# A change to a kernel

A Trainium2 kernel in raw Bass. Each change is traced through the code before it is run; then its result is given, and at the end why.

## The inputs

From the reference program:

~~~python
D_MODEL = 2048
BATCH = 1
SEQ = 256
DEPTH = 1
MEM_LEN = 256
A_HEADS = 6
A_HEAD_DIM = 128
A_KV_RANK = 256
IDX_HEADS = 16
IDX_DIM = 64
TOPK_MAX = 256
Q_BLOCK = 128
B_HEADS = 12
B_KV_HEADS = 2
B_HEAD_DIM = 64
WINDOW = 128
BAND_BLOCK = 128
C_HEADS = 4
C_HEAD_DIM = 128
NUM_BUCKETS = 32
MAX_DISTANCE = 128
EPS = 1e-6
A_WIDTH = A_HEADS * A_HEAD_DIM
B_WIDTH = B_HEADS * B_HEAD_DIM
B_KV_WIDTH = B_KV_HEADS * B_HEAD_DIM
C_WIDTH = C_HEADS * C_HEAD_DIM
N_BRANCH = 3
IN_SIZES = (A_WIDTH, A_KV_RANK, IDX_HEADS * IDX_DIM, IDX_DIM, IDX_HEADS, A_WIDTH,
            B_WIDTH, B_KV_WIDTH, B_KV_WIDTH, B_WIDTH,
            C_WIDTH, C_WIDTH,
            N_BRANCH * D_MODEL)
IN_COLS = sum(IN_SIZES)
N_META = 16
POOL_WIDTH = D_MODEL // 2
POOL_WINDOWS = (2, 4, 8, 16)
N_POOL_GROUPS = len(POOL_WINDOWS)
POOL_GROUP_DIM = POOL_WIDTH // N_POOL_GROUPS
CONV_WIDTH = D_MODEL // 2
CONV_KERNEL = 31
D_FF = 4 * D_MODEL
IN_COLS_2 = POOL_WIDTH + 2 * CONV_WIDTH + 2 * D_MODEL
def setup_inputs(seed=0):
    out = dict(first_inputs(seed))
    for name, value in second_inputs(seed + 1).items():
        if name != "x":
            out[name + "_2"] = value
    return out
def setup_inputs(seed=0):
    import zlib
    import numpy as np
    out = dict(_drawn_inputs(seed))
    spreads = {}
    factors = {'norm_g': 2.907,
     'kv_norm_g': 8.0,
     'idx_k_ln_g': 4.277,
     'idx_k_ln_b': 7.786,
     'q_norm_a': 8.0,
     'k_norm_a': 8.0,
     'q_norm_b': 8.0,
     'k_norm_b': 8.0,
     'sinks_b': 200.0,
     'mem_norm_g': 8.0,
     'q_norm_c': 8.0,
     'k_norm_c': 8.0,
     'gate_bias': 8.0,
     'b_dw_2': 200.0,
     'conv_ln_b_2': 200.0,
     'meta_2': 6.211,
     'g_pre_mix_2': 8.0,
     'pool_scale_2': 8.0,
     'conv_ln_g_2': 64.0,
     'g_post_mix_2': 8.0,
     'g_pre_mlp_2': 8.0,
     'g_post_mlp_2': 8.0}
    for name, (base, spread) in spreads.items():
        noise = np.random.default_rng([zlib.crc32(name.encode()), seed]).standard_normal(out[name].shape)
        drawn = base * np.exp(spread * noise) if base else spread * noise
        out[name] = __import__('jax').numpy.asarray(drawn.astype(out[name].dtype))
    for name, factor in factors.items():
        out[name] = (out[name] * factor).astype(out[name].dtype)
    return out
~~~

## The kernel

This version passes the check below. Parts that the changes do not touch are left out, as marked.

~~~python
import math
from contextlib import ExitStack
import numpy as np
import concourse.bass as bass
from concourse import mybir
F32 = mybir.dt.float32
F32R = mybir.dt.float32r
ALU = mybir.AluOpType
ACT = mybir.ActivationFunctionType
AX = mybir.AxisListType.X
P = 128
D = 2048
KT = D // P
# ... lines 14 to 30 left out
ROW = 512
SLAB = 4
STAGES = 8
COPIES = 16
PAIRS = 4
# ... lines 36 to 111 left out
def build(nc, A, out):
    ctx = ExitStack()
    with ctx:
# ... lines 115 to 120 left out
        stage = at("stage", 0, [P, STAGES, SLAB, GROUP])
        w_high = at("w_high", 32, [P, PAIRS, SLAB, GROUP], F32R)
        w_low = at("w_low", 48, [P, PAIRS, SLAB, GROUP], F32R)
        stage_rows = at("stage_rows", 0, [P, STAGES, 2, ROW])
        high_rows = at("high_rows", 32, [P, PAIRS, 2, ROW], F32R)
        low_rows = at("low_rows", 48, [P, PAIRS, 2, ROW], F32R)
# ... lines 127 to 136 left out
        Z = 85
# ... lines 138 to 141 left out
        mem_t = at("mem_t", Z + 64, [P, KT, T])
# ... lines 143 to 198 left out
        first_high = at("first_high", Z + 98, [P, 3, 2, ROW], F32R)
# ... lines 200 to 223 left out
        landed = [sem(f"landed{s}") for s in range(STAGES)]
        issued, high_done, split_done, used, acc_free = sem("issued"), sem("high_done"), sem("split_done"), sem("used"), sem("acc_free")
        act_link, dve_link, pool_link = sem("act_link"), sem("dve_link"), sem("pool_link")
        S = {}
        def s(name):
            if name not in S:
                S[name] = sem(name)
            return S[name]
        starts = bucket_starts()
        A = {n: (v[0] if v.shape[0] == 1 else v) for n, v in A.items()}
# ... lines 234 to 245 left out
        INDEX_AT = {"early": {21: 0, 22: 2, 25: 4, 26: 6, 29: 8, 30: 10}, "late": {0: 12, 1: 14}}
# ... lines 247 to 252 left out
        def unit_table(stage):
            return {name: {at[stage]: UNITS[first + i] for i, at in enumerate(places)} for name, (first, places) in PLACES.items()}
# ... lines 255 to 294 left out
        class Tokens:
            def __init__(self, pair, first):
                self.pair, self.first = pair, first
            def __getitem__(self, at):
                _, k, half, cols = at
                return self.pair[:, k, half, self.first + cols.start:self.first + cols.stop]
# ... lines 301 to 304 left out
        order = [
            ("mem_kv", Job(1, [by_rows(A["w_mem_kv"], c * ROW, [2] * 8, mem_pair, ("pair_ready", 0)) for c in range(2)], 1, in_turns=8)),
# ... lines 307 to 313 left out
        for w, b, slabs, before in (("w_up_a", 0, 3, 0), ("w_up_c", 2, 2, 3), ("w_up_b", 1, 3, 5)):
# ... lines 315 to 342 left out
        def load_slab(sp, job, i, u, idx):
# ... lines 344 to 346 left out
            slot = n_static % STAGES
            sp.wait_ge(split_done, n + 1)
            sp.sem_inc(issued, 1)
            rows = slice((p.row0 + k) * P, (p.row0 + k + kt) * P)
            src = p.w[rows, bass.ds(p.col0 + step * p.stride, p.cols)] if p.stride else p.w[POOL_ORDER[step], :, :]
            sp.dma_start((stage_rows if p.by_rows else stage)[:, slot, 0:kt, 0:p.cols], src.rearrange("(k p) n -> p k n", p=P)).then_inc(landed[slot], 16)
        def round_high(act, job, i, u, idx):
            n, n_static = job.slab(i, u, idx)
            p, _, k, kt, _ = job.pieces[idx]
            slot, pr = n_static % STAGES, n_static % PAIRS
            act.wait_ge(landed[slot], 16 * (n_static // STAGES + 1) + i * (16 * (job.unroll * job.S // STAGES)))
            if job is jobs["w_up_first"] and idx < 3:
                act.activation(first_high[:, idx], stage_rows[:, slot], ACT.Copy).then_inc(high_done, 1)
                return
            act.wait_ge(used, n + 1)
            src, high = (stage_rows, high_rows) if p.by_rows else (stage, w_high)
            act.activation(high[:, pr, 0:kt, 0:p.cols], src[:, slot, 0:kt, 0:p.cols], ACT.Copy).then_inc(high_done, 1)
        def subtract_low(dve, job, i, u, idx):
            n, n_static = job.slab(i, u, idx)
            p, _, k, kt, _ = job.pieces[idx]
            slot, pr = n_static % STAGES, n_static % PAIRS
            dve.wait_ge(high_done, n + 1)
            if job is jobs["w_up_first"] and idx < 3:
                dve.tensor_tensor(first_low[:, idx], stage_rows[:, slot], first_high[:, idx].bitcast(F32), ALU.subtract).then_inc(split_done, 1)
                return
            src, high, low = (stage_rows, high_rows, low_rows) if p.by_rows else (stage, w_high, w_low)
            dve.tensor_tensor(low[:, pr, 0:kt, 0:p.cols], src[:, slot, 0:kt, 0:p.cols],
                              high[:, pr, 0:kt, 0:p.cols].bitcast(F32), ALU.subtract).then_inc(split_done, 1)
# ... lines 375 to 404 left out
        def by_tile(pe, job, i, u, between):
            pieces = list(enumerate(job.pieces))[-job.by_tile:]
            for t in range(2):
                for idx, (p, part, k0, kt, _) in pieces:
# ... lines 409 to 411 left out
                    if t == 0:
# ... lines 413 to 415 left out
                        pe.wait_ge(split_done, STAGES + n + 1)
                    bk = acc[:, 2 * bank + t, 0:p.cols]
                    for k in range(kt):
                        final = k0 + k == sum(p.slabs) - 1
                        high, low = high_rows[:, pr, k, 0:p.cols], low_rows[:, pr, k, 0:p.cols]
# ... lines 421 to 429 left out
                    mm.then_inc(s("tile0_done"), 1)
        def first_by_tile(pe, job, between):
            g, bank, _ = job.group(0, 0, 0)
            pe.wait_ge(acc_free, g + 1)
            for t in range(2):
                for idx in range(4):
                    n, n_static = job.slab(0, 0, idx)
                    p, _, k0, kt, _ = job.pieces[idx]
                    if t == 0:
                        pe.wait_ge(split_done, STAGES + n + 1)
                        pe.wait_ge(s("tile0_ready"), idx + 1)
                    else:
                        pe.wait_ge(s("pair_ready"), 24 + idx + 1)
                    bk = acc[:, 2 * bank + t, 0:p.cols]
                    high_src, low_src = (first_high[:, idx], first_low[:, idx]) if idx < 3 else (high_rows[:, n_static % PAIRS], low_rows[:, n_static % PAIRS])
                    for k in range(kt):
                        x_high, x_low = (p.rows[:, k0 + k, half, t * P:(t + 1) * P] for half in range(2))
                        pe.matmul(bk, x_high, high_src[:, k, :], start=k0 + k == 0, stop=False)
                        pe.matmul(bk, x_high, low_src[:, k, :], start=False, stop=False)
                        mm = pe.matmul(bk, x_low, high_src[:, k, :], start=False, stop=False)
                    if t == 1:
                        mm.then_inc(used, 1)
                    between(t, idx)
        def multiply(pe, job, i, u, beside=None, between=None, first_slab=None):
            for idx, (p, part, k0, kt, last) in enumerate(job.pieces):
                if job.by_tile and i * job.unroll + u == job.steps - 1 and idx >= job.S - job.by_tile:
                    if idx == job.S - job.by_tile:
                        by_tile(pe, job, i, u, between)
                    continue
                if job is jobs["w_up_first"] and idx < 4:
                    if idx == 0:
                        first_by_tile(pe, job, between)
                    continue
                n, n_static = job.slab(i, u, idx)
                g, bank, _ = job.group(i, u, part)
# ... lines 465 to 471 stand in the diff
                if not by_k:
# ... lines 473 to 479 stand in the diff
                        bk = acc[:, 2 * bank + t, 0:p.cols]
                        x_high, x_low = (p.rows[:, k0 + k, half, t * P:(t + 1) * P] for half in range(2))
                        pe.matmul(bk, x_high, high, start=first, stop=False)
                        pe.matmul(bk, x_high, low, start=False, stop=False)
                        mm = pe.matmul(bk, x_low, high, start=False, stop=final)
                for j in range(0 if p.rows else p.cols // P):
                    bk = acc[:, 2 * bank + j, :]
                    def tile(w, k):
                        return w[:, pr, k, j * P:(j + 1) * P]
                    if p.width:
                        for k in range(kt):
                            first, final = k0 + k == 0, last and k == kt - 1
                            a, b = p.rhs(k0 + k if p.stride else 2 * POOL_ORDER[u] + k)
                            dst = bk[:, 0:p.width]
                            pe.matmul(dst, tile(w_high, k), b, start=first, stop=False)
                            pe.matmul(dst, tile(w_low, k), a, start=False, stop=False)
                            mm = pe.matmul(dst, tile(w_high, k), a, start=False, stop=final)
                        continue
                    opened, ks = k0 == 0, range(kt)
                    if opened:
                        pe.matmul(bk, tile(w_high, 0), p.rhs(0)[0], start=True, stop=False, skip_group_check=True)
                    for k in ks:
                        pe.matmul(bk[:, 0:T], tile(w_low, k), p.rhs(k0 + k)[1], start=False, stop=False, skip_group_check=True)
                    for k in ks[1 if opened else 0:]:
                        mm = pe.matmul(bk, tile(w_high, k), p.rhs(k0 + k)[0], start=False, stop=last and k == kt - 1, skip_group_check=True)
                mm.then_inc(used, 1)
                if beside:
                    beside((i * job.unroll + u) * job.S + idx)
        def group_done(eng, job, i, u, part=0):
            g, bank, last = job.group(i, u, part)
            eng.wait_ge(used, PAIRS + last + 1)
            return acc[:, 2 * bank:2 * bank + 2, :], g
        def folded(name, group):
            return 2 + jobs[name].group0 + group + 1
        def fold(dve, dst, banks):
            return dve.tensor_reduce(dst, banks.rearrange("p j (h t) -> p j t h", h=2), AX, ALU.add)
        block = ctx.enter_context(nc.Block())
        @block.sync
        def _(sp):
            def other_params():
                sp.dma_start(params[:, N0:PARAMS], A["params"][:, N0:PARAMS]).then_inc(s("params_in"), 16)
                sp.dma_start(relT[:], A["rel_bias_t"]).then_inc(s("params_in"), 16)
                sp.dma_start(sinks, A["sinks_b"].partition_broadcast(P)).then_inc(s("sinks_in"), 16)
            x_of_rows = A["x"][0] if A["x"].shape[0] == 1 else A["x"]
            for name in names:
                job = jobs[name]
                if name == "mem_kv":
# ... lines 527 to 535 stand in the diff
                        for c, lo, hi in MEM_AFTER.get(n, ()):
                            sp.dma_start(mem_t[:, lo:hi, :], A["mem_t"][:, lo:hi, :]).then_inc(s(f"mem_in{c}"), 16)
                        if n in X_AFTER:
                            for c in X_AFTER[n]:
                                cols = slice(c * 512, (c + 1) * 512)
                                sp.dma_start(x_in[:, :, cols], xr[:, cols].rearrange("(t p) d -> p t d", p=P)).then_inc(s("x_in"), 16)
                        if n == 9:
                            other_params()
                    sp.wait_ge(s("pair_ready"), 8)
                    sp.dma_start(mem_in[:], A["mem"].rearrange("(t p) d -> p t d", p=P)).then_inc(s("mem_rows_in"), 16)
                    continue
                repeat(sp, job.steps, job.unroll, lambda i, u: [load_slab(sp, job, i, u, idx) for idx in range(job.S)])
            for e in range(8):
                t, r = e // 4, e % 4
                sp.wait_ge(s("rows_ready"), e + 1)
                sp.dma_start(out[0, t * P:(t + 1) * P, r * ROW:(r + 1) * ROW], y_rows[:, t, r * ROW:(r + 1) * ROW]).then_inc(s("stored"), 16)
            sp.wait_ge(s("stored"), 16 * 8)
        @block.gpsimd
        def _(pool):
            link = Chain(pool, pool_link)
            link(pool.memset(ones[:], 1.0))
            pool.sem_inc(s("consts"), 1)
            link(pool.memset(ident[:], 0.0))
            link(pool.affine_select(out=ident[:], in_=ident[:], compare_op=ALU.not_equal, fill=1.0, base=0,
                                    pattern=[[-1, P]], channel_multiplier=1))
            pool.sem_inc(s("consts"), 1)
            link(pool.memset(halves[:], 0.0))
            link(pool.memset(halves[0:64, 0:1], 1.0))
            link(pool.memset(halves[64:128, 1:2], 1.0))
            link(pool.memset(zrow[:], 0.0))
            pool.sem_inc(s("consts"), 1)
            pool.wait_ge(s("bias_rows"), 1)
            link(pool.memset(brow[:, T:3 * P], NEG))
            band = brow[:, 0:T - WINDOW]
            link(pool.affine_select(out=band, in_=band, compare_op=ALU.is_ge, fill=NEG, base=A_HEADS - 1,
                                    pattern=[[0, T - WINDOW]], channel_multiplier=-1))
            pool.dma_start(bias_dram.ap(), brow[:, 0:3 * P].unsqueeze(1).to_broadcast([NB, COPIES, 3 * P])).then_inc(s("bias_out"), 16)
            pool.wait_ge(s("bias_out"), 16)
            for r in range(P // COPIES):
                first = r * COPIES
                pool.wait_ge(used, PAIRS + jobs["early"].slab0 + READ_AT + 2 * r)
                pool.dma_start(toep[first:first + COPIES, :, :],
                               bass.AP(bias_dram, P - 1 - first, [[3 * P - 1, COPIES], [3 * P * COPIES, NB], [1, T]])).then_inc(s("toep_in"), 16)
# ... lines 579 to 591 left out
            def gated(first, src, gates, tiles):
                for r in range(tiles // 2):
                    q = first + r
# ... lines 595 to 617 left out
            pool.wait_ge(s("pv_copied"), len(HEADS))
            pool.dma_start(meta_in[:], A["meta_2"]).then_inc(s("meta_in"), 16)
            pool.dma_start(meta_t[:], A["meta_t"]).then_inc(s("meta_in"), 16)
            pool.dma_start(x_rows[:], (A["x"][0] if A["x"].shape[0] == 1 else A["x"]).rearrange("(t p) d -> p t d", p=P)).then_inc(s("x_back"), 16)
            gated(5, late[:, L_BQ:L_BQ + 6, :], L_BGATE, 6)
            for n in (10, 11):
                load_bias(n)
            for g in range(4):
                pool.wait_ge(s("glu_sig"), g + 1)
                v = glu[:, 2 * g:2 * g + 2, TAPS - 1 - META:]
                pool.tensor_tensor(v, v, gate[:, g % 2, :].rearrange("p (a t) -> p a t", a=2), ALU.mult).then_inc(s("glu_done"), 1)
            for q, g in enumerate(POOL_ORDER):
                pool.wait_ge(s("pooled"), q + 1)
                if q:
                    pool.wait_ge(s("d_made"), q)
                src = z_pool[:, 2 * g:2 * g + 2, :]
                reach = 1
                for r in range(g + 1):
                    dst = window[:, r % 2, :].rearrange("p (a t) -> p a t", a=2)
                    link(pool.tensor_tensor(dst[:, :, 2 * reach - 1:TM], src[:, :, 2 * reach - 1:TM], src[:, :, reach - 1:TM - reach], ALU.add))
                    src = dst
                    reach *= 2
                pool.sem_inc(s("windowed"), 1)
            pool.wait_ge(used, PAIRS + jobs["conv_out"].slab0)
            pool.dma_start(mix_gain[:], A["g_post_mix_2"].partition_broadcast(P)).then_inc(s("mix_gain_in"), 16)
            pool.dma_start(gain_rows[:], A["g_post_mlp_2"].partition_broadcast(P)).then_inc(s("gain_in"), 16)
            pool.wait_ge(s("gain_in"), 16)
            for e in range(6):
                r, t = e // 2, e % 2
                v = y_rows[:, t, r * ROW:(r + 1) * ROW]
                pool.wait_ge(s("row_squared"), e + 1)
                pool.tensor_tensor(v, v, gain_rows[:, r * ROW:(r + 1) * ROW], ALU.mult).then_inc(s("y_scaled"), 1)
        @block.scalar
        def _(act):
            def rounding(name, body=None, beside=None, at_once=False):
# ... lines 653 to 658 stand in the diff
                act.activation(r, r, ACT.Sqrt).then_inc(s("chain_root"), 1)
            def chain_root(c):
                a, b = CHAINS[c]
                act.wait_ge(s("chain_var"), c + 1)
                act.activation(rs[:, a:b], rs[:, a:b], ACT.Sqrt).then_inc(s("chain_root"), 1)
            def high_unit(pair, gain, q, first):
                act.wait_ge(s("turned_pe"), q + 1)
                for a in range(2):
                    k = 2 * q + a
                    act.activation(pair[:, k, 0, :], aux[:, q % 4, a * T:(a + 1) * T], ACT.Copy, scale=column(gain, k)).then_inc(s("pair_high"), 1)
            def high_mem(k):
                act.activation(mem_pair[:, k, 0, :], mem_t[:, k, :], ACT.Copy, scale=column("mem_norm_g", k)).then_inc(s("pair_high"), 1)
            def high_mem_unit(q):
                if q == 1:
                    act.wait_ge(s("mem_in4"), 16)
                elif q % 2 == 0:
                    act.wait_ge(s(f"mem_in{q // 2}"), 16)
                for k in (2 * q, 2 * q + 1):
                    high_mem(k)
            def row_squares(src, kind, t, done):
                act.activation(junk[:], src[:, t, :], ACT.Square, accum_out=sq[:, RS[kind] + t:RS[kind] + t + 1]).then_inc(s(done), 1)
            act.wait_ge(s("consts"), 1)
            act.activation(rs[:, 0:1], ones[:, 0:1], ACT.Sqrt)
# ... lines 682 to 696 stand in the diff
                for t in range(2):
                    act.activation(dst[:, t, :], banks[:, t, :], ACT.Copy).then_inc(s("mem_rows"), 1)
                act.wait_ge(s("mem_rows"), 2 * step + 2)
                act.sem_inc(acc_free, 1)
            def lead_mem(n):
                if n in MEM_UNIT_AT:
                    high_mem_unit(MEM_UNIT_AT[n])
            def beside_mem(n):
                if n == 7:
                    act.wait_ge(s("x_in"), 64)
                    row_squares(x_in, "x", 0, "input_squared")
                    act.wait_ge(s("input_squared"), 1)
                    row_squares(x_in, "x", 1, "input_squared")
                    chain_root(0)
                if n == 10:
                    act.wait_ge(s("params_in"), 32)
                if n == 14:
                    mem_evacuate(0, mk_rows)
                if 11 <= n < 15:
                    for q in (2 * (n - 11), 2 * (n - 11) + 1):
                        high_unit(hT, "norm_g", q, 8)
                if n == 15:
                    mem_evacuate(1, mv_rows)
            stream(act, round_high, "mem_kv", beside=beside_mem, lead=lead_mem)
            rounding("ikw")
            def square_steps(name, n):
                i = stages(SQUARE_AT[name], n, 0)
                if i is None:
                    return
                kind, r = SQUARED[i]
                if i >= 2:
                    act.wait_ge(s("summed"), i - 1)
                if kind == "ik":
                    act.wait_ge(s("ik_copied"), 1)
                    act.activation(square[:, 0, 0:T], ikn[:], ACT.Square).then_inc(s("squared"), 1)
# ... lines 732 to 751 left out
            def index_steps(name, n):
                first = stages(INDEX_AT[name], n, 0)
                for h in () if first is None else (first, first + 1):
# ... lines 755 to 758 left out
            def head_steps(name, n):
                unit = stages(TURN_AT[name], n, 0)
                if unit is not None:
# ... lines 762 to 771 left out
                    act.activation(dst, turned_banks[:, 0:w], ACT.Copy).then_inc(s("probs_copied"), len(unit))
# ... lines 773 to 788 left out
            def turned_keys(dst, bank, gain, turned, count, done):
                act.wait_ge(s(turned), count)
                act.activation(dst, aux[:, bank, :].rearrange("p (a t) -> p a t", a=2), ACT.Copy, scale=gain).then_inc(s(done), 1)
            def beside_early(n):
# ... lines 793 to 810 left out
                if n == 17:
                    for a in range(2):
                        act.activation(ckv_pair[:, a, 0, :], early[:, E_CKV + a, :], ACT.Copy, scale=column("kv_norm_g", a)).then_inc(s("ckv_high"), 1)
# ... lines 814 to 816 left out
            def kv_body(i, u, part):
# ... lines 818 to 823 left out
                for t in range(2):
                    act.activation(kv_rows[:, t, r * ROW:(r + 1) * ROW], banks[:, t, :], ACT.Copy, scale=rs_col("ckv", t)).then_inc(s("kv_rows"), 1)
                act.wait_ge(s("kv_rows"), 2 * r + 2)
                act.sem_inc(acc_free, 1)
            def bkv_body(i, u, part):
                banks, group = group_done(act, jobs["bkv"], 0, 0)
                act.wait_ge(acc_free, 2 + group)
                for t in range(2):
                    act.activation(bkv[:, t, :], banks[:, t, 0:2 * P], ACT.Copy).then_inc(s("bkv_rows"), 1)
# ... lines 833 to 839 left out
            def beside_late(name):
                def steps(n):
# ... lines 842 to 859 left out
                    if n == 55:
                        act.wait_ge(s("bk_turned"), 1)
                        act.activation(kT_b[:], aux[:, 1, 0:T], ACT.Copy, scale=k_gain[:, 2:3]).then_inc(s("kb_ready"), 1)
# ... lines 863 to 874 left out
            def silu(name, first, steps, gates, rounds, n):
                r = {0: 0, 1: 1, 4: 2}.get(n, rounds)
                if r < rounds:
                    if r == 0:
                        act.wait_ge(s("gate_used"), steps)
                    silu_step(first + r, gates, r)
# ... lines 881 to 894 left out
            def high_turned(pair, q, bank, turned_sem, done):
                act.wait_ge(s(turned_sem), q + 1)
                act.activation(pair[:, 2 * q:2 * q + 2, 0, :], aux[:, bank, :].rearrange("p (a t) -> p a t", a=2), ACT.Copy).then_inc(s(done), 1)
            def high_scaled(pair, q, bank, first_col, gain, turned_sem, done):
                act.wait_ge(s(turned_sem), q + 1)
                for a in range(2):
                    k = 2 * q + a
                    act.activation(pair[:, k, 0, first_col:first_col + T], aux[:, bank, a * T:(a + 1) * T], ACT.Copy,
                                   scale=column(gain, k)).then_inc(s(done), 1)
# ... lines 904 to 957 left out
            def d_high(name, n):
# ... lines 959 to 963 left out
                act.activation(d_pair[:, 2 * g:2 * g + 2, 0, :], tmp[:, q % 2, 0:2 * T].rearrange("p (a t) -> p a t", a=2), ACT.Copy).then_inc(s("d_high"), 1)
# ... lines 965 to 985 left out
            def conv_high(q):
# ... lines 987 to 989 left out
                act.activation(conv_pair[:, 2 * q:2 * q + 2, 0, :], conv[:, 2 * q:2 * q + 2, :], ACT.Copy).then_inc(s("conv_high"), 1)
            def sigmoid_rows(dst, banks, done, count):
                for t in range(2):
                    act.activation(dst[t], banks[:, t, :], ACT.Sigmoid, scale=rs_1[:, t:t + 1]).then_inc(s(done), 1)
                act.wait_ge(s(done), count)
                act.sem_inc(acc_free, 1)
            def gate_b_body(i, u, part):
                r = 4 * i + u
                banks, group = group_done(act, jobs["conv_gates"], i, u, part)
                if part == 1:
                    for a in range(2):
                        k = 2 * POOL_ORDER[r] + a
                        act.activation(y_pair[:, k, 0, :], banks[:, a, 0:T], ACT.Copy, scale=column("pool_scale_2", k)).then_inc(s("y_high"), 1)
# ... lines 1003 to 1036 left out
            def high_tile(q, t):
                for a in range(2):
                    k = 2 * q + a
                    act.activation(u2[:, k, 0, t * P:(t + 1) * P], aux[:, q, (2 * a + t) * P:(2 * a + t + 1) * P], ACT.Copy,
# ... lines 1041 to 1088 left out
                r = 2 * i + u
                for t in range(2):
                    e = 2 * r + t
                    act.wait_ge(s("down"), 24 + e + 1)
                    if e >= 2:
                        act.wait_ge(s("row_squared"), e - 1)
                    act.activation(square[:, e % 2, 0:ROW], y_rows[:, t, r * ROW:(r + 1) * ROW], ACT.Square,
                                   accum_out=row_sums[:, t, r:r + 1]).then_inc(s("row_squared"), 1)
                    if r == 3:
                        act.wait_ge(s("chain_var"), 11 + t)
                        act.activation(out_rs[:, t:t + 1], out_rs[:, t:t + 1], ACT.Sqrt).then_inc(s("chain_root"), 1)
            for q in range(4):
                rounding(f"w_up{q}", beside=beside_up0 if q == 0 else None)
                rounding(f"w_down{q}", last_down if q == 3 else None)
        @block.tensor
        def _(pe):
            def products(name, beside=None, between=None, first=None):
                job = jobs[name]
                if beside:
                    for step in range(job.steps):
                        multiply(pe, job, step // job.unroll, step % job.unroll, beside, between, None if step else first)
                    return
                repeat(pe, job.steps, job.unroll, lambda i, u: multiply(pe, job, i, u))
            def keep_running(count, bank):
                for _ in range(count):
                    pe.transpose(aux[:, bank, P:2 * P], ident[:], ident[:])
            pe.sem_inc(used, PAIRS)
            pe.wait_ge(s("consts"), 2)
            keep_running(5, 2)
            pe.wait_ge(s("consts"), 3)
            def turn_unit(src, q, first):
                if q >= 4:
                    pe.wait_ge(s("pair_ready"), first + q - 3)
                for a in range(2):
                    k = 2 * q + a
                    for t in range(2):
# ... lines 1125 to 1138 stand in the diff
                    if n == 11:
                        pe.wait_ge(s("x_scaled"), 2)
                    for q in (2 * (n - 11), 2 * (n - 11) + 1):
                        turn_unit(x_in, q, 8)
            products("mem_kv", beside_mem, first=first_products)
            products("ikw")
            def sum_steps(name, n):
                for i in SUM_AT[name].get(n, ()):
                    head_sums(i)
            def head_sums(i):
                kind, r = SQUARED[i]
                pe.wait_ge(s("squared"), i + 1)
                if i == 1:
                    pe.wait_ge(s("ik_ready"), 1)
                if i == 5:
                    pe.wait_ge(s("chain_done"), 4)
                base = SUMS[kind]
                for t in range(2):
                    for a in range(1 if kind == "ik" else 2):
                        v = square[:, i % 2, a * T + t * P:a * T + (t + 1) * P]
                        if kind == "ik":
                            mm = pe.matmul(aux[:, 1, base + t:base + t + 1], v[0:IDX_DIM, :], ones[0:IDX_DIM, 0:1], start=True, stop=True)
                        elif kind == "ckv":
                            mm = pe.matmul(aux[:, 1, base + t:base + t + 1], v, ones[:, 0:1], start=(a == 0), stop=(a == 1))
                        elif kind == "bq":
                            c = base + t * B_HEADS + 2 * (2 * r + a)
                            mm = pe.matmul(aux[:, 1, c:c + 2], v, halves[:], start=True, stop=True)
                        else:
                            c = base + t * (A_HEADS if kind == "aq" else C_HEADS) + 2 * r + a
                            mm = pe.matmul(aux[:, 1, c:c + 1], v, ones[:, 0:1], start=True, stop=True)
                mm.then_inc(s("summed"), 1)
            def turn_keys(rows, bank, p, done):
                for a in range(2):
                    h = 2 * p + a
                    for t in range(2):
                        mm = pe.transpose(aux[:, bank, (2 * a + t) * P:(2 * a + t + 1) * P], rows[:, t, h * P:(h + 1) * P], ident[:])
                mm.then_inc(s(done), 1)
            def index_steps(name, n):
                first = stages(INDEX_AT[name], n, 0)
                for h in () if first is None else (first, first + 1):
# ... lines 1179 to 1303 left out
            def turn_rows(rows, q, bank, done):
# ... lines 1305 to 1308 left out
                mm.then_inc(s(done), 1)
# ... lines 1310 to 1398 left out
                products(f"w_up{q}", turn_f if q == 0 else None)
                products(f"w_down{q}", (lambda n: None) if q == 3 else None)
        @block.vector
        def _(dve):
            link = Chain(dve, dve_link)
            dve.sem_inc(split_done, STAGES)
            dve.sem_inc(acc_free, 2)
            def bias_rows(eighth):
                dve.wait_ge(s("consts"), 3)
                for b in range(eighth * BUCKETS // 8, (eighth + 1) * BUCKETS // 8):
                    lo = T - starts[b + 1]
                    hi = T - starts[b]
                    mm = dve.tensor_scalar(brow[:, lo:hi], zrow[:, lo:hi], relT[:, b:b + 1], None, ALU.add)
                if eighth < 7:
                    return
                mm.then_inc(s("bias_rows"), 1)
            def variance_of(r, src, inv_d, eps):
                dve.tensor_scalar(r, src, inv_d, eps, ALU.mult, ALU.add).then_inc(s("chain_var"), 1)
                dve.wait_ge(s("chain_root"), 8)
                link(dve.reciprocal(r, r))
            def chain_var(c, *parts):
                for kind, first, src, inv_d, eps in parts:
                    n = src.shape[-1]
                    link.put(dve.tensor_scalar(rs[:, RS[kind] + first:RS[kind] + first + n], src, inv_d, eps, ALU.mult, ALU.add))
                dve.wait_ge(dve_link, link.n)
                dve.sem_inc(s("chain_var"), 1)
            def chain_inverse(c):
                a, b = CHAINS[c]
                dve.wait_ge(s("chain_root"), c + 1)
                link(dve.reciprocal(rs[:, a:b], rs[:, a:b]))
                dve.sem_inc(s("chain_done"), 1)
            def own_tile(kind, t, n):
                return sq[:, RS[kind] + t * n:RS[kind] + (t + 1) * n]
            def own(kind, n):
                return sq[:, RS[kind]:RS[kind] + n]
# ... lines 1434 to 1440 stand in the diff
                                                      in1=pair[:, k, 0, :].bitcast(F32), op0=ALU.mult, op1=ALU.subtract))
                dve.wait_ge(dve_link, link.n)
                dve.sem_inc(s("pair_ready"), 1)
            def low_mem(k, done):
# ... lines 1445 to 1468 stand in the diff
                job = jobs[name]
                def body(i, u, part):
                    banks, group = group_done(dve, job, i, u)
                    g = i * job.unroll + u
                    dve.wait_ge(acc_free, 2 + group)
                    fold(dve, dst[:, bass.ds(tile0 + g * 2, 2), :], banks).then_inc(acc_free, 1)
                return body
            def lead_mem(n):
                if n in MEM_UNIT_AT:
                    low_mem_unit(MEM_UNIT_AT[n])
            def beside_mem(n):
                if n == 7:
                    dve.wait_ge(s("input_squared"), 2)
                    chain_var(0, ("x", 0, own("x", 2), 1.0 / D, EPS))
                    chain_inverse(0)
                    for t in range(2):
                        dve.tensor_scalar(x_in[:, t, :], x_in[:, t, :], rs_col("x", t), None, ALU.mult).then_inc(s("x_scaled"), 1)
                if n == 9:
                    dve.wait_ge(s("params_in"), 32)
                    for i, (a, b) in enumerate((("q_norm_a", "k_norm_a"), ("q_norm_c", "k_norm_c"), ("q_norm_b", "k_norm_b"))):
                        link(dve.tensor_tensor(k_gain[:, i:i + 1], column(a), column(b), ALU.mult))
                if n == 12:
                    for half in range(2):
                        dve.tensor_scalar(center[:, half * 64:half * 64 + 64], ident[0:64, 0:64], 1.0 / IDX_DIM, None, ALU.subtract).then_inc(s("center"), 1)
                if 11 <= n < 15:
                    for q in (2 * (n - 11), 2 * (n - 11) + 1):
                        low_unit(hT, "norm_g", q, 8)
            stream(dve, subtract_low, "mem_kv", None, link, 0, beside_mem, lead_mem)
            def ikw_body(i, u, part):
                banks, group = group_done(dve, jobs["ikw"], i, u)
                dve.wait_ge(acc_free, 2 + group)
                dve.tensor_reduce(ikw[:], banks[:, 0, :].rearrange("p (h t) -> p t h", h=2), AX, ALU.add).then_inc(acc_free, 1)
            splitting("ikw", ikw_body)
            def scale_heads(rows, width, kind, t, h, total):
                v = rows[:, t, h * width:(h + 1) * width]
                link.put(dve.tensor_scalar(v, v, rs_col(kind, t * total + h), None, ALU.mult))
            def index_steps(name, n):
                first = stages(INDEX_AT[name], n, 0)
                if first == 0:
                    link(dve.memset(score[:], 0.0))
                for h in () if first is None else (first, first + 1):
# ... lines 1510 to 1516 left out
                if first == IDX_HEADS - 2:
# ... lines 1518 to 1599 left out
            def split_step(q, r):
# ... lines 1601 to 1603 left out
                dve.tensor_tensor(o_pair[:, 2 * r:2 * r + 2, 1, :], v, o_pair[:, 2 * r:2 * r + 2, 0, :].bitcast(F32), ALU.subtract).then_inc(s("o_split"), 1)
            def beside_early(n):
# ... lines 1606 to 1647 left out
                if n == 18:
                    dve.wait_ge(s("ckv_high"), 2)
                    for a in range(2):
                        link.put(dve.scalar_tensor_tensor(out=ckv_pair[:, a, 1, :], in0=early[:, E_CKV + a, :], scalar=column("kv_norm_g", a),
                                                          in1=ckv_pair[:, a, 0, :].bitcast(F32), op0=ALU.mult, op1=ALU.subtract))
# ... lines 1653 to 1699 left out
            def low_turned(pair, q, bank, high_sem, done):
                dve.wait_ge(s(high_sem), q + 1)
                dve.tensor_tensor(pair[:, 2 * q:2 * q + 2, 1, :], aux[:, bank, :].rearrange("p (a t) -> p a t", a=2),
                                  pair[:, 2 * q:2 * q + 2, 0, :].bitcast(F32), ALU.subtract).then_inc(s(done), 1)
            def low_scaled(pair, q, bank, first_col, gain, high_sem, past):
                dve.wait_ge(s(high_sem), past + 2 * q + 2)
                for a in range(2):
                    k = 2 * q + a
                    ins = dve.scalar_tensor_tensor(out=pair[:, k, 1, first_col:first_col + T], in0=aux[:, bank, a * T:(a + 1) * T], scalar=column(gain, k),
                                                   in1=pair[:, k, 0, first_col:first_col + T].bitcast(F32), op0=ALU.mult, op1=ALU.subtract)
# ... lines 1710 to 1777 left out
            def beside_wo(n):
                merged_low("w_o", n)
                if n == META_AT + 1:
# ... lines 1781 to 1788 left out
                    dve.tensor_tensor(uT[:, :, 1, 0:META], v, uT[:, :, 0, 0:META].bitcast(F32), ALU.subtract).then_inc(s("meta_ready"), 1)
# ... lines 1790 to 1848 left out
            def d_steps(name, n):
                q = D_AT[name].get(n - 1)
                if q is not None:
                    g = POOL_ORDER[q]
                    dve.wait_ge(s("d_high"), q + 1)
                    dve.tensor_tensor(d_pair[:, 2 * g:2 * g + 2, 1, :], tmp[:, q % 2, 0:2 * T].rearrange("p (a t) -> p a t", a=2),
                                      d_pair[:, 2 * g:2 * g + 2, 0, :].bitcast(F32), ALU.subtract).then_inc(s("d_ready"), 1)
# ... lines 1856 to 1862 left out
                dve.scalar_tensor_tensor(out=tmp[:, q % 2, 0:2 * T].rearrange("p (a t) -> p a t", a=2),
                                         in0=window[:, g % 2, :].rearrange("p (a t) -> p a t", a=2)[:, :, META:TM], scalar=1.0 / POOL_WINDOWS[g],
                                         in1=z_pool[:, 2 * g:2 * g + 2, META:TM], op0=ALU.mult, op1=ALU.subtract).then_inc(s("d_made"), 1)
# ... lines 1866 to 1868 left out
            def grp_body(i, u, part):
# ... lines 1870 to 1874 left out
                for a in range(2):
                    k = 2 * POOL_ORDER[r] + a
                    link.put(dve.scalar_tensor_tensor(out=y_pair[:, k, 1, :], in0=banks[:, a, 0:T], scalar=column("pool_scale_2", k),
                                                      in1=y_pair[:, k, 0, :].bitcast(F32), op0=ALU.mult, op1=ALU.subtract))
# ... lines 1879 to 1890 left out
            def layer_norm_steps(n):
# ... lines 1892 to 1896 left out
                if n == LN_MEAN + 1:
                    dve.wait_ge(s("conv_sum"), 1)
                    link(dve.tensor_scalar(rstd[:, T:2 * T], aux[:, 1, 0:T], 1.0 / CONV_W, None, ALU.mult))
                    for k in range(8):
                        ins = dve.tensor_tensor(conv[:, k, :], conv[:, k, :], rstd[:, T:2 * T], ALU.subtract)
# ... lines 1902 to 1928 left out
            def conv_low(q):
                dve.wait_ge(s("conv_high"), q + 1)
                dve.tensor_tensor(conv_pair[:, 2 * q:2 * q + 2, 1, :], conv[:, 2 * q:2 * q + 2, :], conv_pair[:, 2 * q:2 * q + 2, 0, :].bitcast(F32),
                                  ALU.subtract).then_inc(s("conv_ready"), 1)
# ... lines 1933 to 1985 left out
            def low_tile(q, t):
                dve.wait_ge(s("u2_high"), 8 * t + 2 * q + 2)
                for a in range(2):
                    k, own = 2 * q + a, slice(t * P, (t + 1) * P)
                    link.put(dve.scalar_tensor_tensor(out=u2[:, k, 1, own], in0=aux[:, q, (2 * a + t) * P:(2 * a + t + 1) * P], scalar=column("g_pre_mlp_2", k),
                                                      in1=u2[:, k, 0, own].bitcast(F32), op0=ALU.mult, op1=ALU.subtract))
# ... lines 1992 to 2042 left out
            def up_body(name, first=0):
                job = jobs[name]
                def body(i, u, part):
                    banks, _ = group_done(dve, job, i, u, part)
                    g = first + i * job.unroll + u + part
# ... lines 2048 to 2055 left out
                    dve.tensor_tensor(lo, v, hi.bitcast(F32), ALU.subtract).then_inc(s("f_ready"), 1)
# ... lines 2057 to 2109 left out
_NAMES = ["x", "mem", "w_in", "w_kv_up", "sinks_b", "w_mem_kv", "w_up_a", "w_up_b", "w_up_c", "gate_bias", "w_o", "meta_2", "w_in_2",
# ... lines 2111 to 2113 left out
def laid_out(inputs):
# ... lines 2115 to 2121 left out
    arrays["mem_t"] = np.asarray(inputs["mem"]).reshape(T, KT, P).transpose(2, 1, 0)
# ... lines 2123 to 2136 left out
~~~

## The check

Each version is built for the chip and then run in the instruction-level simulator with its race detector on. The run must end, and the outputs must be finite and agree with the reference within bounds. A version can fail by a data race, a semaphore race, a deadlock, NaN or inf, wrong values, a read of memory that it has not written, or a refusal by the build. The simulator fills memory that was never written with NaN and refuses most reads of bytes that still belong to an earlier tile.

## Change 1, to the kernel above

~~~diff
--- before.py
+++ after.py
@@ -465,7 +465,7 @@
                 if k0 == 0:
                     pe.wait_ge(acc_free, g + 1)
                 pr = n_static % PAIRS
-                by_k = first_slab if idx == 0 else None
+                by_k = first_slab if idx < 2 else None
                 if p.ready and not by_k:
                     name, before = p.ready
                     pe.wait_ge(s(name), before + ((0 if p.stride else 2 * u) + k0 + kt + 1) // 2)
@@ -473,7 +473,7 @@
                     pe.wait_ge(split_done, STAGES + n + 1)
                 for k in range(kt if p.rows else 0):
                     if by_k:
-                        by_k(k)
+                        by_k(idx, k)
                     first, final = k0 + k == 0, last and k == kt - 1
                     high, low = (v[:, pr, k, 0:p.cols] for v in ((high_rows, low_rows) if p.by_rows else (w_high, w_low)))
                     for t in range(2):
@@ -527,9 +527,10 @@
                     xr = x_of_rows
                     for n in range(job.S):
                         if n == 0:
-                            sp.dma_start(mem_t[:, 0:2, :], A["mem_t"][:, 0:2, :]).then_inc(s("mem_in0"), 16)
+                            sp.dma_start(mem_t[:, 0, :], A["mem_t"][:, 0, :]).then_inc(s("mem_in0"), 16)
+                        if n < 2:
                             for k in range(2):
-                                sp.dma_start(stage_rows[:, 0, k, :], A["w_mem_kv"][k * P:(k + 1) * P, 0:ROW]).then_inc(s("first_in") if k == 0 else landed[0], 16)
+                                sp.dma_start(stage_rows[:, n, k, :], A["w_mem_kv"][k * P:(k + 1) * P, n * ROW:(n + 1) * ROW]).then_inc(s(f"first_in{n}") if k == 0 else landed[n], 16)
                             sp.sem_inc(issued, 1)
                         else:
                             load_slab(sp, job, 0, 0, n)
@@ -653,6 +654,7 @@
                 stream(act, round_high, name, body, beside=beside, at_once=at_once)
             head_count = [0]
             act.dma_start(params[:, 0:N0], A["params"][:, 0:N0]).then_inc(s("params0_in"), 16)
+            act.dma_start(mem_t[:, 1, :], A["mem_t"][:, 1, :]).then_inc(s("mem_in5"), 16)
             def root():
                 r = rstd[:, 0:T]
                 act.wait_ge(s("chain_var"), 8)
@@ -682,15 +684,17 @@
             act.wait_ge(s("params0_in"), 16)
             act.wait_ge(s("mem_in0"), 16)
             high_mem(0)
-            act.wait_ge(s("first_in"), 16)
-            act.activation(high_rows[:, 0, 0, :], stage_rows[:, 0, 0, :], ACT.Copy).then_inc(s("pair_high"), 1)
-            high_mem(1)
-            act.wait_ge(landed[0], 16)
-            act.activation(high_rows[:, 0, 1, :], stage_rows[:, 0, 1, :], ACT.Copy).then_inc(high_done, 1)
-            for q in range(1, 4):
+            for n in range(2):
+                act.wait_ge(s(f"first_in{n}"), 16)
+                act.activation(high_rows[:, n, 0, :], stage_rows[:, n, 0, :], ACT.Copy).then_inc(s("first_high"), 1)
+                if n == 0:
+                    act.wait_ge(s("mem_in5"), 16)
+                    high_mem(1)
+                act.wait_ge(landed[n], 16)
+                act.activation(high_rows[:, n, 1, :], stage_rows[:, n, 1, :], ACT.Copy).then_inc(high_done, 1)
+            high_mem_unit(1)
+            for q in range(2, 4):
                 round_high(act, jobs["mem_kv"], 0, 0, q)
-                if q == 1:
-                    high_mem_unit(1)
             def mem_evacuate(step, dst):
                 banks, group = group_done(act, jobs["mem_kv"], 0, 0, step)
                 act.wait_ge(acc_free, 2 + group)
@@ -1125,14 +1129,14 @@
                         mm = pe.transpose(aux[:, q % 4, (2 * a + t) * P:(2 * a + t + 1) * P], src[:, t, k * P:(k + 1) * P], ident[:])
                 mm.then_inc(s("turned_pe"), 1)
             pe.wait_ge(s("mem_in0"), 16)
-            keep_running(4, 2)
-            pe.wait_ge(s("first_in"), 16)
-            keep_running(4, 2)
-            def first_products(k):
+            keep_running(3, 2)
+            pe.wait_ge(s("first_in0"), 16)
+            keep_running(3, 2)
+            def first_products(n, k):
                 if k == 0:
-                    pe.wait_ge(s("first_unit"), 2)
+                    pe.wait_ge(s("first_unit"), 2 + n)
                     return
-                pe.wait_ge(split_done, STAGES + 1)
+                pe.wait_ge(split_done, STAGES + n + 1)
                 pe.wait_ge(s("pair_ready"), 1)
             def beside_mem(n):
                 if 11 <= n < 15:
@@ -1434,7 +1438,7 @@
             def sums(kind, n):
                 return aux[:, 1, SUMS[kind]:SUMS[kind] + n]
             def low_unit(pair, gain, q, first):
-                dve.wait_ge(s("pair_high"), 2 * (first + q) + 3)
+                dve.wait_ge(s("pair_high"), 2 * (first + q) + 2)
                 for a in range(2):
                     k = 2 * q + a
                     link.put(dve.scalar_tensor_tensor(out=pair[:, k, 1, :], in0=aux[:, q % 4, a * T:(a + 1) * T], scalar=column(gain, k),
@@ -1445,24 +1449,27 @@
                 return dve.scalar_tensor_tensor(out=mem_pair[:, k, 1, :], in0=mem_t[:, k, :], scalar=column("mem_norm_g", k),
                                                 in1=mem_pair[:, k, 0, :].bitcast(F32), op0=ALU.mult, op1=ALU.subtract).then_inc(done, 1)
             def low_mem_unit(q):
-                dve.wait_ge(s("pair_high"), 2 * q + 3)
+                dve.wait_ge(s("pair_high"), 2 * q + 2)
                 low_mem(2 * q, s("mem_low"))
                 dve.wait_ge(s("mem_low"), q)
                 low_mem(2 * q + 1, s("pair_ready"))
-            def first_low_rows(k, done):
-                dve.tensor_tensor(low_rows[:, 0, k, :], stage_rows[:, 0, k, :], high_rows[:, 0, k, :].bitcast(F32), ALU.subtract).then_inc(done, 1)
+            def first_low_rows(n, k, done):
+                dve.tensor_tensor(low_rows[:, n, k, :], stage_rows[:, n, k, :], high_rows[:, n, k, :].bitcast(F32), ALU.subtract).then_inc(done, 1)
             dve.wait_ge(s("pair_high"), 1)
             low_mem(0, s("first_unit"))
+            dve.wait_ge(s("first_high"), 1)
+            first_low_rows(0, 0, s("first_unit"))
             dve.wait_ge(s("pair_high"), 2)
-            first_low_rows(0, s("first_unit"))
-            dve.wait_ge(s("pair_high"), 3)
             low_mem(1, s("pair_ready"))
             dve.wait_ge(high_done, 1)
-            first_low_rows(1, split_done)
-            for q in range(1, 4):
+            first_low_rows(0, 1, split_done)
+            dve.wait_ge(s("first_high"), 2)
+            first_low_rows(1, 0, s("first_unit"))
+            dve.wait_ge(high_done, 2)
+            first_low_rows(1, 1, split_done)
+            low_mem_unit(1)
+            for q in range(2, 4):
                 subtract_low(dve, jobs["mem_kv"], 0, 0, q)
-                if q == 1:
-                    low_mem_unit(1)
             def splitting(name, body, links=0, beside=None, at_once=False):
                 stream(dve, subtract_low, name, body, link, links, beside, at_once=at_once)
             def fold_into(name, dst, tile0=0, done=None):
~~~

### Trace

1. The diff, hunk by hunk.
- multiply: `by_k` now covers idx 0 and 1, and is called as `by_k(idx, k)`.
- sync: `mem_in0` carries only `mem_t[:, 0, :]`. Slabs 0 and 1 are each loaded in two halves, the first on `first_in{n}` and the second on `landed[n]`.
- scalar: an added DMA of `mem_t[:, 1, :]` on `mem_in5`; the hand-written head covers slabs 0 and 1 with a new semaphore `first_high`; `high_mem_unit(1)` follows slab 1.
- tensor: 3+3 warming transposes replace 4+4, `first_in` becomes `first_in0`, and `first_products(n, k)` has two indices.
- vector: both `pair_high` thresholds drop by one, `first_low_rows` gains n, and the head is reordered.

2. Slab geometry. Does slab 1 hold columns 512..1023 of rows 0..255? The job has two `by_rows` pieces, c = 0 and 1, of eight 2-row-tile slabs, with `in_turns=8`. The `Job` class is left out; by `in_turns=8` the first pieces likely alternate. Slab 1 is then c = 1, k = 0, 1. The new source `A["w_mem_kv"][k * P:(k + 1) * P, n * ROW:(n + 1) * ROW]` at n = 1 is that block.

3. SP order. `if n < 2 ... else: load_slab` gives n = 0 and 1 two DMAs and one `issued` each, and n = 2 onward `load_slab`. Slab 1 skips the `split_done >= 2` wait; DVE presets 8 and slot 1 has had no user, so nothing is lost. `landed[1]` receives 16 from slab 1 (second half only), so slab 9 brings it to 32. `round_high` at n_static 9 waits 16*(9//8+1) = 32. The counts agree. No two DMAs in flight share `first_in0`, `first_in1`, `landed[0]` or `landed[1]`: slot 1 is reloaded only after `split_done >= 10`, and ACT waited for 16 on both halves before that.

4. Reuse of stage slot 1. At n = 9 SP waits `split_done >= 10`, that is 8 plus slabs 0 and 1. The tenth count comes from `first_low_rows(1, 1, split_done)`. Does it cover the read in `first_low_rows(1, 0, ...)`? That instruction is earlier on DVE. The Trainium skill (VectorE) says that the next DVE op does not start until the pipe empties, and (PSUM) that the VectorE queue is strict FIFO, so the earlier read has ended. ACT's reads of both halves ended before DVE passed `first_high >= 2` and `high_done >= 2`. Slot 1 is free when overwritten.

5. `mem_t` parts. Host layout is [P, KT, T], so `A["mem_t"][:, 1, :]` is [128, 256], matching the tile slice. Who reads k = 1? `high_mem(1)` after `act.wait_ge(s("mem_in5"), 16)`, and `low_mem(1)` on DVE after `pair_high >= 2`, which follows it. Who reads k = 0? `high_mem(0)` after `mem_in0` = 16, which still has exactly one DMA, and `low_mem(0)` on DVE after `pair_high >= 1`, which follows it. Does `mem_in5` clash with a chunk from `MEM_AFTER`? Its table is left out, but the printed consumers use mem_in4 for q = 1 and mem_in1..3 for q = 2, 4, 6. Nothing printed uses 5. A DMA issued by ACT is legal, and the line before it does so for `params`.

6. ACT by hand: mem 0 (pair_high 1); rows(0,0) (first_high 1); mem 1 (pair_high 2); rows(0,1) (high_done 1); rows(1,0) (first_high 2); rows(1,1) (high_done 2); unit 1 (pair_high 4); `round_high` 2 and 3 (high_done 3, 4). The omitted `used >= n + 1` wait for slab 1 is `used >= 2`, met by the preset 4, with no earlier user of pair slot 1.

7. DVE by hand: pair_high 1, low 0 (first_unit 1); first_high 1, rows(0,0) (first_unit 2); pair_high 2, low 1 (pair_ready 1); high_done 1, rows(0,1) (split_done 9); first_high 2, rows(1,0) (first_unit 3); high_done 2, rows(1,1) (split_done 10); `low_mem_unit(1)` waits `pair_high >= 4`, then pair_ready 2; `subtract_low` at 2 waits high_done 3. Every wait but that on DVE's own `mem_low` names something ACT reaches without waiting for DVE in this head. `first_high`, `first_unit` and `pair_high` each have one incrementing engine, and its increments arrive in order.

8. Thresholds with the extra `pair_high` count gone. Unit q of mem finishes at 2q + 2: q = 1 gives 4, q = 7 gives 16. `low_unit(hT, ..., q, 8)` waits 2*(8+q)+2: q = 0 gives 18, q = 7 gives 32, and ACT's `high_unit` reaches just those. Left at +3, the last would have hung at 33; the change lowers both waits. `low_mem` semantics are unchanged: `mem_low >= 1` at q = 1 has one increment.

9. PE. idx 0, k = 0 waits first_unit 2: low_rows[0,0], mem_pair 0 high and low, and through DVE's waits high_rows[0,0]. k = 1 waits split_done 9 and pair_ready 1. For idx 1 the ready and split waits are skipped; `by_k(1, 0)` waits first_unit 3, which implies high_rows[1,0] and low_rows[1,0], and mem_pair 0 was covered at idx 0. `by_k(1, 1)` waits split_done 10, with pair_ready 1 for mem_pair 1. Both occur before the matmuls of that k, since `by_k` stands first in the k loop. Idx 2 waits pair_ready (2+2+1)//2 = 2 and split_done 11, reached at steps 6 and 7.

10. Is the wait for the accumulator kept? `k0 == 0` at idx 1 waits `acc_free >= g + 1` = 2, DVE's preset. It stands outside the skipped branch. Pair slot 1 is rewritten at slab 5 after `used >= 6`, i.e. PE's slab 1 done; MATMULs complete in program order, so its k = 0 reads are finished too.

11. Possible cycle through `mem_in4`: ACT stops at `high_mem_unit(1)` until SP issues that part. SP runs freely to n = 7 on the preset 8. At n = 8 it needs split_done 9, at n = 9 it needs 10, both supplied before unit 1. Nothing in this loop blocks it earlier than before. PE's `keep_running` writes aux bank 2 only, fewer times.

12. Names and space. `s("first_high")` shares a string with the tensor `first_high`; `S` is a separate dictionary, and `s("center")` already exists beside a `center` operand. Three more semaphores are used in net (`first_in1`, `first_high`, `mem_in5`); the total cannot be formed from the printed lines. No other printed line uses `first_in`. No memory is added.

13. Weighing. No fault is found in printed lines. The riskiest new access is PE's read of `high_rows[:, 1, 0]` and `low_rows[:, 1, 0]` with the usual waits skipped; it is closed by `pe.wait_ge(s("first_unit"), 2 + n)` against `first_low_rows(1, 0, s("first_unit"))`. What remains is hidden users of `pair_high` and the semaphore total. The forecast is that the version passes.

Verdict before the run: it passes the check (chance of passing: 90 in 100).

### Result

The version passed the check. It also gave the right result on a Trainium2 chip.

## Why change 1 passed

A near version failed with a semaphore race:

~~~text
SemaphoreRace: Activation (I-2989) waits for semaphore $117 first_in >= 16, which can be met by SP (I-136) (incremented it to 16) and also by SP (I-139) (incremented it to 32): on hardware the wait may pass after either.
~~~

From that version to this one:

~~~diff
--- before.py
+++ after.py
@@ -531,5 +531,5 @@
                         if n < 2:
                             for k in range(2):
-                                sp.dma_start(stage_rows[:, n, k, :], A["w_mem_kv"][k * P:(k + 1) * P, n * ROW:(n + 1) * ROW]).then_inc(s("first_in") if k == 0 else landed[n], 16)
+                                sp.dma_start(stage_rows[:, n, k, :], A["w_mem_kv"][k * P:(k + 1) * P, n * ROW:(n + 1) * ROW]).then_inc(s(f"first_in{n}") if k == 0 else landed[n], 16)
                             sp.sem_inc(issued, 1)
                         else:
@@ -686,5 +686,5 @@
             high_mem(0)
             for n in range(2):
-                act.wait_ge(s("first_in"), 16 * (n + 1))
+                act.wait_ge(s(f"first_in{n}"), 16)
                 act.activation(high_rows[:, n, 0, :], stage_rows[:, n, 0, :], ACT.Copy).then_inc(s("first_high"), 1)
                 if n == 0:
@@ -1131,5 +1131,5 @@
             pe.wait_ge(s("mem_in0"), 16)
             keep_running(3, 2)
-            pe.wait_ge(s("first_in"), 16)
+            pe.wait_ge(s("first_in0"), 16)
             keep_running(3, 2)
             def first_products(n, k):
~~~

The easiest place to break is the arrival of the two first halves. SP now issues `stage_rows[:, n, 0, :]` for n = 0 and n = 1 with no wait between them, so both DMAs can be in flight together. The line that keeps this right is `.then_inc(s(f"first_in{n}") if k == 0 else landed[n], 16)`. Each `first_in{n}` then has one DMA, and `act.wait_ge(s(f"first_in{n}"), 16)` can be met only by the half about to be rounded.

The near version put both on `first_in`, with ACT waiting 16 and then 32. The message names that pair: Activation I-2989 waits for 16, and SP I-136 (to 16) and SP I-139 (to 32) can both meet it. The Trainium skill on DMA gives the reason. Up to 16 engines add their counts independently, so early counts of the second DMA can fill the first wait before the first half has landed, and ACT would round partly unwritten rows. The rule comes from the message and that page alike. PE's `pe.wait_ge(s("first_in"), 16)` had the same ambiguity but only paces `keep_running`; the message does not name it. The near version on a chip: not run.

PE's reads for slab 1 are covered by `pe.wait_ge(s("first_unit"), 2 + n)` and `split_done` at 10.

The trace in hindsight. The forecast was right. Step 3 decided it: "No two DMAs in flight share `first_in0`, `first_in1`", which is what the near version violated. One reason is false. Step 4 says "the next DVE op does not start until the pipe empties"; the same page adds that an op which is not held starts earlier. What orders the two here is the in-order VectorE queue, and slot 1 is released only when the later op completes. The recounts hold: 16 and 32 on `landed[1]`, 4, 18 and 32 on `pair_high`, 9 to 11 on `split_done`, and three more semaphores. Step 2 rested on the left-out `Job`, and steps 5 and 11 on the left-out `MEM_AFTER`; the pass settles these and the semaphore total.

To carry over. When one hand-written load becomes a loop of DMAs with no wait between them, check that every wait below the total count has a semaphore of its own; on a shared one, 16 does not tell which transfer has landed; only 32 tells that both have.
